# A change to a kernel

A Trainium2 kernel in Tile for eight cores. Each change is traced through the code before it is run; then its result is given, and at the end why.

## The inputs

From the reference program:

~~~python
D_MODEL = 2048
BATCH = 1
SEQ = 128
DEPTH = 1
DEC_BATCH = 1
DEC_SEQ = 256
PAST_LEN = 128
GRID_W = 64
HEAD_DIM = 128
D_MIX = D_MODEL
D_ATTN = D_MIX // 2
D_CONV = D_MIX - D_ATTN
N_HEADS = D_ATTN // HEAD_DIM
N_KV_HEADS = 2
GQA_GROUP = N_HEADS // N_KV_HEADS
D_KV = N_KV_HEADS * HEAD_DIM
CONV_WIDTH = 3
N_EXPERTS = 16
EC_CAPACITY_FACTOR = 2
D_FF_EXPERT = D_MODEL // 2
Q_BLOCK = 128
ROPE_THETA = 10000.0
RMS_EPS = 1e-6
D_IN_PROJ = D_ATTN + 2 * D_KV + 3 * D_CONV
N_MOD = 6
kernel_name = "hybrid_attn_shortconv_ec_moe_dit_step"
_drawn_inputs = setup_float32
def setup_float32(seed: int = 0) -> dict:
    key = jax.random.key(0)
    ks = jax.random.split(key, 24)
    f32 = jnp.float32
    nrm = lambda k, shape, s: jax.random.normal(k, shape, f32) * s
    d_in_s = D_MODEL ** -0.5
    return {
        "x_prompt": nrm(ks[0], (BATCH, SEQ, D_MODEL), 1.0),
        "x_sample": nrm(ks[1], (DEC_BATCH, DEC_SEQ, D_MODEL), 1.0),
        "cache_k": nrm(ks[2], (DEC_BATCH, DEPTH, PAST_LEN, N_KV_HEADS, HEAD_DIM), 1.0),
        "cache_v": nrm(ks[3], (DEC_BATCH, DEPTH, PAST_LEN, N_KV_HEADS, HEAD_DIM), 1.0),
        "c": nrm(ks[4], (DEC_BATCH, D_MODEL), 1.0),
        "c_ctx": nrm(ks[5], (D_MODEL,), 1.0),
        "w_ada": nrm(ks[6], (DEPTH, D_MODEL, N_MOD * D_MODEL), 0.5 * d_in_s),
        "b_ada": nrm(ks[7], (DEPTH, N_MOD * D_MODEL), 0.02),
        "g_norm1": 1.0 + nrm(ks[8], (DEPTH, D_MODEL), 0.02),
        "w_in": nrm(ks[9], (DEPTH, D_MODEL, D_IN_PROJ), d_in_s),
        "g_q": 1.0 + nrm(ks[10], (DEPTH, HEAD_DIM), 0.02),
        "g_k": 1.0 + nrm(ks[11], (DEPTH, HEAD_DIM), 0.02),
        "conv_w": nrm(ks[12], (DEPTH, CONV_WIDTH, D_CONV), CONV_WIDTH ** -0.5),
        "g_attn_out": 1.0 + nrm(ks[13], (DEPTH, D_ATTN), 0.02),
        "g_conv_out": 1.0 + nrm(ks[14], (DEPTH, D_CONV), 0.02),
        "w_out": nrm(ks[15], (DEPTH, D_MIX, D_MODEL), D_MIX ** -0.5),
        "g_norm2": 1.0 + nrm(ks[16], (DEPTH, D_MODEL), 0.02),
        "w_router": nrm(ks[17], (DEPTH, D_MODEL, N_EXPERTS), d_in_s),
        "w_gate": nrm(ks[18], (DEPTH, N_EXPERTS, D_MODEL, D_FF_EXPERT), d_in_s),
        "w_up": nrm(ks[19], (DEPTH, N_EXPERTS, D_MODEL, D_FF_EXPERT), d_in_s),
        "w_down": nrm(ks[20], (DEPTH, N_EXPERTS, D_FF_EXPERT, D_MODEL), D_FF_EXPERT ** -0.5),
    }
def setup_float32(seed=0):
    import zlib
    import numpy as np
    out = dict(_drawn_inputs(seed))
    spreads = {}
    factors = {'g_norm1': 2.997, 'g_q': 8.0, 'g_attn_out': 8.0, 'g_conv_out': 8.0, 'g_norm2': 8.0}
    for name, (base, spread) in spreads.items():
        noise = np.random.default_rng([zlib.crc32(name.encode()), seed]).standard_normal(out[name].shape)
        drawn = base * np.exp(spread * noise) if base else spread * noise
        out[name] = __import__('jax').numpy.asarray(drawn.astype(out[name].dtype))
    for name, factor in factors.items():
        out[name] = (out[name] * factor).astype(out[name].dtype)
    return out
def setup_inputs():
    return {k: jnp.asarray(v).astype(jnp.bfloat16) for k, v in setup_float32(0).items()}
~~~

## The kernel

This version passes the check below. Parts that the changes do not touch are left out, as marked.

~~~python
import numpy as np
import ml_dtypes
from contextlib import ExitStack
from concourse import mybir
import concourse.bass as bass
BF = mybir.dt.bfloat16
F32 = mybir.dt.float32
F16 = mybir.dt.float16
ALU = mybir.AluOpType
ACTF = mybir.ActivationFunctionType
AX = mybir.AxisListType
ALL = ("core_a", "core_b", "hbm")
GROUPS = [list(range(8))]
EPS = 1e-6
def input_shard_spec():
    return {
        "g_norm2": (None, ALL),
        "w_out": (None, None, ALL),
        "w_router": (None, ALL, None),
        "w_gate": (None, ALL, None, None),
        "w_up": (None, ALL, None, None),
        "w_down": (None, ALL, None, None),
    }
def _tables():
    bf = np.zeros((128, 128 + 32), np.float32)
    bf[:, 0:128] = np.eye(128)
    bf[:, 128:160] = np.arange(1, 33)[None, :]
    cs = np.zeros((128, 2, 256), np.float32)
# ... lines 29 to 33 left out
        cs[d, 0] = np.cos(ang)
        cs[d, 1] = np.sin(ang)
# ... lines 36 to 51 left out
def kernel(tc, ins, outs):
    nc = tc.nc
    V, S, G, T, D = nc.vector, nc.scalar, nc.gpsimd, nc.tensor, nc.sync
# ... lines 55 to 58 left out
    SYNC = mybir.DependencyInfo(mybir.DependencyClass.Sync, mybir.DependencyReason.DATA)
    with ExitStack() as es:
        P1 = es.enter_context(tc.sbuf_pool(name="p1", bufs=1))
        W = es.enter_context(tc.sbuf_pool(name="w", bufs=14))
        B12 = es.enter_context(tc.sbuf_pool(name="b12", bufs=2))
        PS = es.enter_context(tc.psum_pool(name="ps", bufs=2))
        def big(name):
            return PS.tile([128, 1024], F32, name=name, tag="big", bufs=2)
        def sm(name, shape=None, dt=F32):
            return PS.tile(shape or [128, 512], dt, name=name, tag="sm", bufs=4)
        def f3(name, shape=None, dt=F32):
            return P1.tile(shape or [128, 2, 384], dt, name=name, tag="f3", bufs=7)
        def k1(name, shape, dt=F32):
            return P1.tile(shape, dt, name=name, tag="k1", bufs=6)
        def o15(name, shape=None, dt=F32):
            return P1.tile(shape or [128, 384], dt, name=name, tag="o15", bufs=8)
        bulk = []
        DEPTH = 4
        def bulk_dma(out, in_):
            i = D.dma_start(out=out, in_=in_)
            if len(bulk) >= DEPTH:
                tc.add_manual_dep(i.ins, bulk[-DEPTH].ins.name, SYNC, reason="pace")
            bulk.append(i)
            return i
# ... lines 83 to 85 left out
        rows = P1.tile([128, 128], BF, name="rows")
        V.memset(rows[64:128, :], 0.0)
        tb = P1.tile([128, 160], BF, name="tb")
# ... lines 89 to 91 left out
        x_sb = B12.tile([128, 3, 2048], BF, name="x_sb", tag="b12")
# ... lines 93 to 100 left out
        G.dma_start(out=rows[32:48, :], in_=ins["g_norm1"].rearrange("o (k p) -> (o k) p", p=128))
        G.dma_start(out=rows[60:62, :], in_=ins["g_norm2"].rearrange("o (b p) -> (o b) p", p=128))
# ... lines 103 to 115 left out
        G.dma_start(out=rows[72:73, :], in_=ins["g_q"][:, :])
        G.dma_start(out=rows[73:74, :], in_=ins["g_k"][:, :])
        role = P1.tile([128, 8], F32, name="role")
        G.dma_start(out=role[:], in_=rl_d[bass.ds(pidg, 1), :, :].rearrange("o p f -> (o p) f"))
        fc = f3("fc", [128, 640])
        G.dma_start(out=fc[:], in_=fc_d[:])
        ck = P1.tile([128, 2, 128], BF, name="ck")
        G.dma_start(out=ck[:], in_=ins["cache_k"][0, 0])
        cv = P1.tile([128, 2, 128], BF, name="cv")
        G.dma_start(out=cv[:], in_=ins["cache_v"][0, 0])
        wr = P1.tile([128, 2, 16], BF, name="wr")
        G.dma_start(out=wr[:], in_=ins["w_router"][0].rearrange("(b p) e -> p b e", p=128))
        ident = tb[:, 0:128]
        iot = tb[:, 128:160]
        cs = fc[:, 0:512].rearrange("p (a b) -> p a b", a=2)
        rotT = fc[:, 512:640]
        wav = ins["w_ada"][0].rearrange("(k p) c -> p k c", p=128)
        def load_cols(src, off, name):
            t = W.tile([128, 16, 256], BF, name=name, tag="w")
            for h in range(4):
                bulk_dma(t[:, 4 * h : 4 * h + 4, :], src[:, 4 * h : 4 * h + 4, bass.ds(off, 256)])
            return t
# ... lines 138 to 158 left out
        wo = W.tile([128, 16, 256], BF, name="wo", tag="w")
# ... lines 160 to 164 left out
        for e in range(2):
            for nm, dst, src in (("g", wg, ins["w_gate"]), ("u", wu, ins["w_up"])):
                v = src[0, e].rearrange("(k p) f -> p k f", p=128)
                for c in range(4):
                    t = W.tile([128, 4, 1024], BF, name=f"w{nm}{e}{c}", tag="w")
# ... lines 170 to 173 left out
            for c in range(4):
                t = W.tile([128, 2, 2048], BF, name=f"wd{e}{c}", tag="w")
# ... lines 176 to 181 left out
        ones = P1.tile([128, 128], BF, name="ones")
        V.memset(ones[:], 1.0)
        onesf = P1.tile([128, 256], F32, name="onesf")
        V.memset(onesf[:], 1.0)
        epsc = P1.tile([128, 1], F32, name="epsc")
        V.memset(epsc[:], EPS)
        SC = 128 ** -0.5
        lsc = P1.tile([128, 1], F32, name="lsc")
        V.memset(lsc[:], float(np.log(SC)))
        ident16 = P1.tile([128, 128], F16, name="ident16")
        V.tensor_copy(ident16[:], ident)
        identf = P1.tile([128, 128], F32, name="identf")
        V.tensor_copy(identf[:], ident)
        affp = P1.tile([128, 2, 64], F32, name="affp")
        V.memset(affp[:], -1.0)
        hx = []
        for e in range(2):
            h_ = P1.tile([128, 8, 64], BF, name=f"hx{e}")
            V.memset(h_[:], 0.0)
            hx.append(h_)
        ss2 = P1.tile([128, 36], F32, name="ss2")
        V.memset(ss2[:], 0.0)
        def rstd_of(out, in_, n, bias=0.0):
            S.activation(out, in_, ACTF.Ln, bias=epsc[:], scale=1.0 / n)
            S.activation(out, out, ACTF.Exp, scale=-0.5, bias=bias)
        ctp = sm("ctp", [128, 128], BF)
        T.transpose(ctp[:, 0:32], rows[0:32, :], ident[0:32, 0:32])
        cnd = P1.tile([128, 2, 16], F32, name="cnd")
        cndf = cnd[:].rearrange("p a b -> p (a b)")
        V.tensor_copy(cndf, ctp[:, 0:32])
        sg = P1.tile([128, 32], F32, name="sg")
# ... lines 213 to 215 left out
        silT = P1.tile([128, 16, 2], F16, name="silT")
        V.tensor_mul(silT[:].rearrange("p k c -> p c k"), cnd[:], sg[:].rearrange("p (c k) -> p c k", c=2))
        rtp = sm("rtp", [128, 128], BF)
        T.transpose(rtp[:], rows[:, :], ident)
        cols = P1.tile([128, 128], F32, name="cols")
        V.tensor_copy(cols[:], rtp[:])
        g1n = cols[:, 32:48]
        bcol = cols[:, 48:60].rearrange("p (b j) -> p j b", b=2)
        g2n = cols[:, 60:62]
        gat = cols[:, 62:64]
        gcv = cols[:, 64:66]
        cwc = cols[:, 66:72].rearrange("p (b w) -> p w b", b=2)
        gqc = cols[:, 72:73]
        gkc = cols[:, 73:74]
        def mod_cols(js, name):
            ps = sm(name + "_ps")
            n = 0
            m = len(js)
            for j in js:
                for b in range(2):
                    for k in range(16):
                        T.matmul(
                            ps[:, n : n + 2],
                            lhsT=wa[j][:, k, b * 128 : b * 128 + 128],
                            rhs=silT[:, k, :],
                            start=(k == 0),
                            stop=(k == 15),
                        )
                    n += 2
            sb = P1.tile([128, m, 2, 2], F32, name=name)
            V.tensor_tensor(
                sb[:],
                ps[:, 0 : 4 * m].rearrange("p (m b c) -> p m b c", b=2, c=2),
                bcol[:, js[0] : js[0] + m, :].unsqueeze(3).to_broadcast([128, m, 2, 2]),
                ALU.add,
            )
            return sb
        ss1 = P1.tile([128, 3], F32, name="ss1")
        r1 = P1.tile([128, 3], F32, name="r1")
        xT = B12.tile([128, 16, 384], F16, name="xT", tag="b12")
        for t in range(3):
            junk = P1.tile([128, 2048], BF, name="xjunk", tag="ys")
            if t == 1:
                V.scalar_tensor_tensor(
                    junk[:], x_sb[:, t, :], 1.0, x_sb[:, t, :], ALU.mult, ALU.mult, accum_out=ss1[:, t : t + 1]
                )
            else:
                S.activation(junk[:], x_sb[:, t, :], ACTF.Square, accum_out=ss1[:, t : t + 1])
            rstd_of(r1[:, t : t + 1], ss1[:, t : t + 1], 2048)
            rd = P1.tile([128, 128], F16, name="rd", tag="rd", bufs=2)
            V.tensor_scalar_mul(rd[:], identf[:], r1[:, t : t + 1])
            for h in range(4):
# ... lines 268 to 278 left out
                if h % 2 == 0:
                    V.tensor_copy(o, tp[:].rearrange("p (k n) -> p k n", k=4))
                else:
                    S.copy(o, tp[:].rearrange("p (k n) -> p k n", k=4))
        mod1 = mod_cols((0, 1), "mod1")
        mods = P1.tile([128, 8, 8], F32, name="mods")
        with tc.collective(replica_groups=GROUPS, shared_outs=[mods[:]], sems=1, stream="e1") as cc:
            inc = cc.remote_dma_broadcast_einops(
                mods[:], mod1[:].rearrange("p m b c -> p (m b c)"), remote_sem=cc.sems[0], repeat="R p f -> S p R f"
            )
            cc.wait_inc(cc.sems[0], inc, acquire=[mods[:]])
        modv = mods[:].rearrange("p r (m b c) -> p r m b c", m=2, b=2)
        A1 = P1.tile([128, 8, 2, 2], F32, name="A1")
# ... lines 292 to 300 left out
        hT = B12.tile([128, 16, 384], F16, name="hT", tag="b12")
# ... lines 302 to 310 left out
                    (V if e == "V" else G).tensor_scalar(hT[:, k, sl], xT[:, k, sl], sc_, sh_, ALU.mult, ALU.add)
                n += 1
        m0, m1 = role[:, 2:3], role[:, 3:4]
        def proj_start():
            ps = big("pj")
            return ps[:].rearrange("p (b n) -> p b n", b=2)
        def proj_blk(pv, s, b):
            for k in range(16):
                T.matmul(
                    pv[:, b, 0:384],
                    lhsT=wi[s][:, k, b * 128 : b * 128 + 128],
                    rhs=hT[:, k, :],
                    start=(k == 0),
                    stop=(k == 15),
                )
        def norm_rope(src, sqin, gcol, f, nm, bias):
            sq = o15(nm + "sq", [128, 384], BF)
            S.activation(sq[:], sqin, ACTF.Square)
            ssp = sm("ssp")
            T.matmul(ssp[:, 0:384], lhsT=ones[:], rhs=sq[:], start=True, stop=True)
            rp = sm("rp")
            T.matmul(rp[:, 0:256], lhsT=rotT, rhs=src[:, 128:384], start=True, stop=True)
            rs = o15(nm + "rs")
            rstd_of(rs[:], ssp[:, 0:384], 128, bias)
            rt = o15(nm + "rt", [128, 256])
            V.tensor_tensor(rt[:], rp[:, 0:256], cs[:, 1], ALU.mult)
            G.tensor_tensor(src[:, 128:384], src[:, 128:384], cs[:, 0], ALU.mult)
            V.tensor_tensor(src[:, 128:384], src[:, 128:384], rt[:], ALU.add)
            V.tensor_tensor(f, src[:], rs[:], ALU.mult)
        pk = proj_start()
        proj_blk(pk, 1, 0)
        proj_blk(pk, 1, 1)
        kraw = f3("kraw")
        S.copy(kraw[:], pk[:, :, 0:384])
        kr = o15("kr")
        V.tensor_scalar_mul(kr[:], pk[:, 0, 0:384], m0)
        V.scalar_tensor_tensor(kr[:], pk[:, 1, 0:384], m1, kr[:], ALU.mult, ALU.add)
        ku = o15("ku")
        G.tensor_scalar_mul(ku[:], kr[:], gkc)
        pq = proj_start()
        proj_blk(pq, 0, 0)
        kf = P1.tile([128, 384], F16, name="kf")
        norm_rope(ku, kr[:], gkc, kf[:], "k", 0.0)
        qraw = f3("qraw")
        qu, qf = [], o15("qf", [128, 2, 384], F16)
        def q_blk(b):
            u = o15(f"qu{b}")
            V.tensor_scalar_mul(u[:], pq[:, b, 0:384], gqc)
            S.activation(qraw[:, b, :], pq[:, b, 0:384], ACTF.Copy, scale=role[:, 1:2])
            return u
        proj_blk(pq, 0, 1)
        u0 = q_blk(0)
        pv_ = proj_start()
        norm_rope(u0, pq[:, 0, 0:384], gqc, qf[:, 0, :], "q0", lsc[:])
        proj_blk(pv_, 2, 0)
        u1 = q_blk(1)
        norm_rope(u1, pq[:, 1, 0:384], gqc, qf[:, 1, :], "q1", lsc[:])
        vraw = f3("vraw")
        vb = o15("vb", [128, 2, 384], BF)
        S.copy(vb[:, 0, :], pv_[:, 0, 0:384])
        proj_blk(pv_, 2, 1)
        S.copy(vb[:, 1, :], pv_[:, 1, 0:384])
        V.tensor_copy(vraw[:], pv_[:, :, 0:384])
        def pick(out, a, b_, shape, nm):
            tmp = P1.tile(shape, F32, name=nm, tag="pk", bufs=2)
            V.tensor_scalar_mul(tmp[:], a, m0)
            V.scalar_tensor_tensor(out, b_, m1, tmp[:], ALU.mult, ALU.add)
        vsel = P1.tile([128, 4, 128], BF, name="vsel")
        pick(vsel[:, 3, :], cv[:, 0, :], cv[:, 1, :], [128, 128], "vtmp2")
        kcs = P1.tile([128, 128], BF, name="kcs")
# ... lines 381 to 383 left out
        kc = P1.tile([128, 128], BF, name="kc")
        V.tensor_copy(kc[:], kcp[:])
        mx = P1.tile([128, 6], F32, name="mx")
        sme = P1.tile([128, 6], F32, name="sme")
        pes, ptt = {}, {}
        units = [(h, t) for h in range(2) for t in (1, 2, 0)]
        for h, t in units:
            n = 128 if t == 0 else 384
            sp = sm("sp")
            if t == 0:
# ... lines 394 to 403 left out
            V.tensor_scalar_mul(pe[:, 0:n], pe[:, 0:n], sme[:, i : i + 1])
            pes[h, t] = pe
        vp = sm("vp", [128, 2, 3, 128], BF)
        for b in range(2):
            for t in range(3):
                T.transpose(vp[:, b, t, :], vb[:, b, t * 128 : t * 128 + 128], ident)
        vt3 = o15("vt3", [128, 3, 128])
        V.tensor_scalar_mul(vt3[:], vp[:, 0], m0)
        V.scalar_tensor_tensor(vsel[:, 0:3, :], vp[:, 1], m1, vt3[:], ALU.mult, ALU.add)
        vout = P1.tile([128, 2, 128], BF, name="vout")
        V.tensor_copy(vout[:], vp[:, :, 0, :])
        tp_ = f3("tpad", [128, 2, 392])
        G.memset(tp_[:], 0.0)
        G.tensor_mul(tp_[:, :, 1:129], kraw[:, :, 0:128], vraw[:, :, 0:128])
        G.tensor_mul(tp_[:, :, 131:387], kraw[:, :, 128:384], vraw[:, :, 128:384])
        cacc = f3("cacc", [128, 2, 388])
        ctm = f3("ctm", [128, 2, 388])
        conv = f3("conv")
        for b in range(2):
            G.tensor_scalar_mul(cacc[:, b, 0:386], tp_[:, b, 0:386], cwc[:, 0, b : b + 1])
            for w in (1, 2):
                G.tensor_scalar_mul(ctm[:, b, 0:386], tp_[:, b, w : w + 386], cwc[:, w, b : b + 1])
                G.tensor_tensor(cacc[:, b, 0:386], cacc[:, b, 0:386], ctm[:, b, 0:386], ALU.add)
            G.tensor_mul(conv[:, b, 0:128], cacc[:, b, 0:128], qraw[:, b, 0:128])
            G.tensor_mul(conv[:, b, 128:384], cacc[:, b, 130:386], qraw[:, b, 128:384])
        gsel = P1.tile([128, 2], F32, name="gsel")
        V.tensor_scalar_mul(gsel[:], gat, role[:, 0:1])
        V.scalar_tensor_tensor(gsel[:], gcv, role[:, 1:2], gsel[:], ALU.mult, ALU.add)
        mraw = f3("mraw")
        mixs = o15("mixs", [128, 2, 384], BF)
        msq = o15("msq", [128, 2, 384], BF)
        mixa = B12.tile([128, 2, 8, 384], BF, name="mixa", tag="b12")
        for h in range(2):
            pts = P1.tile([128, 4, 256], F16, name=f"pt{h}", tag="pt", bufs=2)
# ... lines 438 to 454 left out
            with tc.collective(replica_groups=GROUPS, shared_outs=[mixa[:, h]], sems=1, stream=f"e2{h}") as cc:
                inc = cc.remote_dma_broadcast_einops(
                    mixa[:, h], mixs[:, h, :], remote_sem=cc.sems[0], repeat="R p f -> S p R f"
                )
                cc.wait_inc(cc.sems[0], inc, acquire=[mixa[:, h]])
        sqp = o15("sqp", [128, 2, 128], BF)
        S.activation(sqp[:], kraw[:, :, 0:128], ACTF.Square)
        spp = sm("spp")
        T.matmul(spp[:, 0:256], lhsT=ones[:], rhs=sqp[:].rearrange("p b n -> p (b n)"), start=True, stop=True)
# ... lines 464 to 471 left out
        kout = P1.tile([128, 2, 128], BF, name="kout")
        V.tensor_copy(kout[:].rearrange("p b n -> p (b n)"), kp[:, 0:256])
        D.dma_start(out=outs[2][0, 0], in_=kout[:])
        D.dma_start(out=outs[3][0, 0], in_=vout[:])
        mod2 = mod_cols((3, 4), "mod2")
        g1c = mod_cols((2,), "g1c")
        g2c = mod_cols((5,), "g2c")
        Gc = P1.tile([128, 2, 2], F32, name="Gc")
        V.scalar_tensor_tensor(
            Gc[:], mod2[:, 1], 1.0, g2n.unsqueeze(2).to_broadcast([128, 2, 2]), ALU.add, ALU.mult
        )
        wrf = P1.tile([128, 2, 16], F32, name="wrf")
        G.tensor_copy(wrf[:], wr[:])
        wrG = P1.tile([128, 2, 2, 16], F32, name="wrG")
        for b in range(2):
            for c in range(2):
                G.tensor_scalar_mul(wrG[:, b, c, :], wrf[:, b, :], Gc[:, b, c : c + 1])
        shb = f3("shb", [128, 2, 2, 128])
        G.tensor_copy(
            shb[:].rearrange("p b c n -> p (b c) n"),
            mod2[:, 0].rearrange("p b c -> p (b c)").unsqueeze(2).to_broadcast([128, 4, 128]),
        )
        sq_ps = sm("ssq")
        for c in range(2):
            for b in range(2):
                T.matmul(
                    sq_ps[:, 4 + c * 16 : 20 + c * 16],
                    lhsT=shb[:, b, c, :],
                    rhs=wrf[:, b, :],
                    start=(b == 0),
                    stop=(b == 1),
                )
        for t in range(3):
            for b in range(2):
                T.matmul(
                    sq_ps[:, t : t + 1],
                    lhsT=msq[:, b, t * 128 : t * 128 + 128],
                    rhs=ones[:, 0:1],
                    start=(b == 0),
                    stop=(b == 1),
                )
        V.tensor_copy(ss2[:, 0:3], sq_ps[:, 0:3])
        V.tensor_copy(ss2[:, 4:36], sq_ps[:, 4:36])
        ssa = P1.tile([128, 8, 36], F32, name="ssa")
        with tc.collective(replica_groups=GROUPS, shared_outs=[ssa[:]], sems=1, stream="e2s") as cc:
            inc = cc.remote_dma_broadcast_einops(ssa[:], ss2[:], remote_sem=cc.sems[0], repeat="R p f -> S p R f")
            cc.wait_inc(cc.sems[0], inc, acquire=[ssa[:]])
        xop = sm("xop", [128, 2, 3, 128], BF)
        for b in range(2):
            for t in range(3):
# ... lines 522 to 524 left out
        sa = P1.tile([128, 2, 3], F32, name="sa")
# ... lines 526 to 528 left out
        ra = P1.tile([128, 2, 3], F32, name="ra")
        rstd_of(ra[:], sa[:], 1024)
        rg = [f3("rg0"), f3("rg1")]
        for g in range(2):
            rb = sm("rb")
            for t in range(3):
                dg = P1.tile([128, 128], F32, name="dg", tag="pk", bufs=2)
                V.tensor_scalar_mul(dg[:], identf[:], ra[:, g, t : t + 1])
                T.matmul(rb[:, t * 128 : t * 128 + 128], lhsT=onesf[:, 0:128], rhs=dg[:], start=True, stop=True)
            for b in range(2):
                for c, sl in ((0, slice(0, 128)), (1, slice(128, 384))):
                    S.activation(rg[g][:, b, sl], rb[:, sl], ACTF.Copy, scale=g1c[:, 0, b, c : c + 1])
        pw = [big("pw0"), big("pw1")]
        for h in range(2):
            for b in range(2):
                for r in range(8):
                    g = r // 4
                    T.matmul(
                        pw[b][:, g * 512 : g * 512 + 384],
                        lhsT=wo[:, 2 * r + h, b * 128 : b * 128 + 128],
                        rhs=mixa[:, h, r, :],
                        start=(h == 0 and r % 4 == 0),
                        stop=(h == 1 and r % 4 == 3),
                    )
        x1T = f3("x1T")
        sqx = f3("sqx")
        for b in range(2):
            ta = o15(f"ta{b}")
            tc_ = o15(f"tc{b}")
            V.tensor_tensor(ta[:], pw[b][:, 0:384], rg[0][:, b, :], ALU.mult)
            G.tensor_tensor(ta[:], ta[:], xoT[:, b, :], ALU.add)
            V.tensor_tensor(tc_[:], pw[b][:, 512:896], rg[1][:, b, :], ALU.mult)
            V.tensor_tensor(x1T[:, b, :], ta[:], tc_[:], ALU.add)
            S.activation(sqx[:, b, :], x1T[:, b, :], ACTF.Square)
        oh = B12.tile([128, 3, 16, 64], F16, name="oh", tag="b12")
        G.memset(oh[:], 0.0)
        lg = sm("lg")
        for t in range(3):
            c = 0 if t == 0 else 1
            for b in range(2):
                T.matmul(
                    lg[:, t * 17 : t * 17 + 16],
                    lhsT=x1T[:, b, t * 128 : t * 128 + 128],
                    rhs=wrG[:, b, c, :],
                    start=(b == 0),
                    stop=(b == 1),
                )
        for t in range(3):
            for b in range(2):
                T.matmul(
                    lg[:, t * 17 + 16 : t * 17 + 17],
                    lhsT=sqx[:, b, t * 128 : t * 128 + 128],
                    rhs=onesf[:, 0:1],
                    start=(b == 0),
                    stop=(b == 1),
                )
        s3 = P1.tile([128, 51], F32, name="s3")
        V.tensor_copy(s3[:], lg[:, 0:51])
        r3 = o15("r3", [128, 8, 51])
        with tc.collective(replica_groups=GROUPS, shared_outs=[r3[:]], sems=1, stream="e3") as cc:
            inc = cc.remote_dma_broadcast_einops(r3[:], s3[:], remote_sem=cc.sems[0], repeat="R p f -> S p R f")
            cc.wait_inc(cc.sems[0], inc, acquire=[r3[:]])
        x1 = P1.tile([128, 3, 256], F32, name="x1")
        for t in range(3):
            xp1 = sm("x1p")
            for b in range(2):
                T.transpose(xp1[:, b * 128 : b * 128 + 128], x1T[:, b, t * 128 : t * 128 + 128], identf[:])
            S.copy(x1[:, t, :], xp1[:, 0:256])
        shs = P1.tile([128, 32], F32, name="shs")
        V.tensor_reduce(shs[:], ssa[:, :, 4:36].rearrange("p r f -> p f r"), AX.X, ALU.add)
        l3 = P1.tile([128, 51], F32, name="l3")
        V.tensor_reduce(l3[:], r3[:].rearrange("p r f -> p f r"), AX.X, ALU.add)
        l3v = l3[:].rearrange("p (t f) -> p t f", t=3)
        r2 = P1.tile([128, 3], F32, name="r2")
        rstd_of(r2[:], l3v[:, :, 16], 2048)
        x1n = o15("x1n", [128, 3, 256], F16)
        aff = P1.tile([128, 3, 16], F32, name="aff")
        for t in range(3):
# ... lines 607 to 610 left out
            G.tensor_scalar_mul(x1n[:, t, :], x1[:, t, :], r2[:, t : t + 1])
        am = P1.tile([128, 3], F32, name="am")
# ... lines 613 to 628 left out
        m8 = P1.tile([64, 4, 8], F32, name="m8")
        V.max(out=m8[:, 0, :], in_=aps[0:64, 0:256])
        V.match_replace(out=wk[0][:], in_to_replace=m8[:, 0, :], in_values=aps[0:64, 0:256], imm_value=-2.0)
        V.max(out=m8[:, 1, :], in_=wk[0][:])
        V.match_replace(out=wk[1][:], in_to_replace=m8[:, 1, :], in_values=wk[0][:], imm_value=-2.0)
# ... lines 634 to 646 left out
        rk = P1.tile([128, 3, 16], BF, name="rk")
# ... lines 648 to 683 left out
        with tc.collective(replica_groups=GROUPS, shared_outs=[xr[:]], sems=1, stream="e5") as cc:
# ... lines 685 to 689 left out
            )
            cc.wait_inc(cc.sems[0], inc, acquire=[xr[:]])
        affv = [affp[:, 0, 0:16], affp[:, 0, 32:48], affp[:, 1, 32:48]]
        st = B12.tile([128, 8, 384], F16, name="st", tag="b12")
        for t in range(3):
            G.tensor_tensor(oh[:, t], oh[:, t], affv[t].unsqueeze(2).to_broadcast([128, 16, 64]), ALU.mult)
            tp = sm("stp", [128, 8, 128], F16)
            for r in range(8):
                T.transpose(tp[:, r, :], oh[:, t, 2 * r : 2 * r + 2, :].rearrange("p e s -> p (e s)"), ident16[:])
            S.copy(st[:, :, t * 128 : t * 128 + 128], tp[:])
        g2b = P1.tile([128, 2, 256], F32, name="g2b", tag="pt", bufs=2)
        gps = sm("gps")
        for c in range(2):
            for b in range(2):
                dg = P1.tile([128, 128], F32, name="dg2", tag="pk", bufs=2)
                V.tensor_scalar_mul(dg[:], identf[:], g2c[:, 0, b, c : c + 1])
                T.matmul(
                    gps[:, c * 256 + b * 128 : c * 256 + b * 128 + 128],
                    lhsT=onesf[:, 0:128],
                    rhs=dg[:],
                    start=True,
                    stop=True,
                )
        S.copy(g2b[:].rearrange("p c n -> p (c n)"), gps[:])
        ys = P1.tile([128, 2048], BF, name="ys", tag="ys")
        for e in range(2):
# ... lines 716 to 755 left out
            V.tensor_copy(ys[sl, 0:1024], yp[0][sl, :])
            S.copy(ys[sl, 1024:2048], yp[1][sl, :])
        yr = W.tile([128, 8, 256], BF, name="yr", tag="w")
        with tc.collective(replica_groups=GROUPS, shared_outs=[yr[:]], sems=1, stream="e6") as cc:
# ... lines 760 to 764 left out
            )
            cc.wait_inc(cc.sems[0], inc, acquire=[yr[:]])
        fin = o15("fin", [128, 3, 256], BF)
        for t in range(3):
# ... lines 769 to 777 left out
        ev = B12.tile([128, 3, 8, 256], BF, name="ev", tag="b12")
        with tc.collective(replica_groups=GROUPS, shared_outs=[ev[:]], sems=1, stream="e7") as cc:
            inc = cc.remote_dma_broadcast_einops(ev[:], fin[:], remote_sem=cc.sems[0], repeat="R p t c -> S p t R c")
            cc.wait_inc(cc.sems[0], inc, acquire=[ev[:]])
        D.dma_start(out=outs[0][0], in_=ev[:, 0].rearrange("p r c -> p (r c)"))
        D.dma_start(
# ... lines 784 to 787 left out
~~~

## The check

Each version is built for the chip and then run in the instruction-level simulator with its race detector on. The run must end, and the outputs must be finite and agree with the reference within bounds. A version can fail by a data race, a semaphore race, a deadlock, NaN or inf, wrong values, a read of memory that it has not written, or a refusal by the build. The simulator fills memory that was never written with NaN and refuses most reads of bytes that still belong to an earlier tile. Tile gives a tile its slot at its first write; tiles of one tag take their slots in the order in which the code first writes them, while other ready work may be reordered; a deadlock over slots is found when the kernel is built. The race detector takes semaphore waits and drains, with what follows from them, as order. Queue order serves between TensorE's matmuls and transposes, except in the row-tile case below; on another engine it does not order a compute instruction's write after an earlier compute instruction's read, whatever the distance. It also counts as data races, when nothing orders them, two engines on one PSUM bank and 32-partition quadrant, reads included; two matmuls from different row tiles of one tiling mode into one bank and quadrant; and two Pool instructions in which different Q7 cores both read or both write the same 16 partitions, the cores being counted from each operand's start partition. A wait on an engine's compute instruction covers its earlier compute instructions. Most reads of SBUF or PSUM bytes last written under another tensor's name are refused, padding included.

## Change 1, to the kernel above

~~~diff
--- before.py
+++ after.py
@@ -215,18 +215,6 @@
         V.reciprocal(sg[:], sg[:])
         silT = P1.tile([128, 16, 2], F16, name="silT")
         V.tensor_mul(silT[:].rearrange("p k c -> p c k"), cnd[:], sg[:].rearrange("p (c k) -> p c k", c=2))
-        rtp = sm("rtp", [128, 128], BF)
-        T.transpose(rtp[:], rows[:, :], ident)
-        cols = P1.tile([128, 128], F32, name="cols")
-        V.tensor_copy(cols[:], rtp[:])
-        g1n = cols[:, 32:48]
-        bcol = cols[:, 48:60].rearrange("p (b j) -> p j b", b=2)
-        g2n = cols[:, 60:62]
-        gat = cols[:, 62:64]
-        gcv = cols[:, 64:66]
-        cwc = cols[:, 66:72].rearrange("p (b w) -> p w b", b=2)
-        gqc = cols[:, 72:73]
-        gkc = cols[:, 73:74]
         def mod_cols(js, name):
             ps = sm(name + "_ps")
             n = 0
@@ -254,12 +242,13 @@
         r1 = P1.tile([128, 3], F32, name="r1")
         xT = B12.tile([128, 16, 384], F16, name="xT", tag="b12")
         for t in range(3):
-            junk = P1.tile([128, 2048], BF, name="xjunk", tag="ys")
             if t == 1:
+                junk = W.tile([128, 2048], BF, name="xjunk1", tag="w")
                 V.scalar_tensor_tensor(
                     junk[:], x_sb[:, t, :], 1.0, x_sb[:, t, :], ALU.mult, ALU.mult, accum_out=ss1[:, t : t + 1]
                 )
             else:
+                junk = P1.tile([128, 2048], BF, name="xjunk", tag="ys")
                 S.activation(junk[:], x_sb[:, t, :], ACTF.Square, accum_out=ss1[:, t : t + 1])
             rstd_of(r1[:, t : t + 1], ss1[:, t : t + 1], 2048)
             rd = P1.tile([128, 128], F16, name="rd", tag="rd", bufs=2)
@@ -280,6 +269,18 @@
                     V.tensor_copy(o, tp[:].rearrange("p (k n) -> p k n", k=4))
                 else:
                     S.copy(o, tp[:].rearrange("p (k n) -> p k n", k=4))
+        rtp = sm("rtp", [128, 128], BF)
+        T.transpose(rtp[:], rows[:, :], ident)
+        cols = P1.tile([128, 128], F32, name="cols")
+        V.tensor_copy(cols[:], rtp[:])
+        g1n = cols[:, 32:48]
+        bcol = cols[:, 48:60].rearrange("p (b j) -> p j b", b=2)
+        g2n = cols[:, 60:62]
+        gat = cols[:, 62:64]
+        gcv = cols[:, 64:66]
+        cwc = cols[:, 66:72].rearrange("p (b w) -> p w b", b=2)
+        gqc = cols[:, 72:73]
+        gkc = cols[:, 73:74]
         mod1 = mod_cols((0, 1), "mod1")
         mods = P1.tile([128, 8, 8], F32, name="mods")
         with tc.collective(replica_groups=GROUPS, shared_outs=[mods[:]], sems=1, stream="e1") as cc:
@@ -323,9 +324,11 @@
                     start=(k == 0),
                     stop=(k == 15),
                 )
-        def norm_rope(src, sqin, gcol, f, nm, bias):
+        def norm_sq(sqin, nm):
             sq = o15(nm + "sq", [128, 384], BF)
             S.activation(sq[:], sqin, ACTF.Square)
+            return sq
+        def norm_rope(src, sq, f, nm, bias):
             ssp = sm("ssp")
             T.matmul(ssp[:, 0:384], lhsT=ones[:], rhs=sq[:], start=True, stop=True)
             rp = sm("rp")
@@ -333,46 +336,46 @@
             rs = o15(nm + "rs")
             rstd_of(rs[:], ssp[:, 0:384], 128, bias)
             rt = o15(nm + "rt", [128, 256])
+            G.tensor_tensor(src[:, 128:384], src[:, 128:384], cs[:, 0], ALU.mult)
             V.tensor_tensor(rt[:], rp[:, 0:256], cs[:, 1], ALU.mult)
-            G.tensor_tensor(src[:, 128:384], src[:, 128:384], cs[:, 0], ALU.mult)
             V.tensor_tensor(src[:, 128:384], src[:, 128:384], rt[:], ALU.add)
             V.tensor_tensor(f, src[:], rs[:], ALU.mult)
         pk = proj_start()
         proj_blk(pk, 1, 0)
         proj_blk(pk, 1, 1)
+        kr = o15("kr")
+        S.activation(kr[:], pk[:, 0, 0:384], ACTF.Copy, scale=m0)
+        V.scalar_tensor_tensor(kr[:], pk[:, 1, 0:384], m1, kr[:], ALU.mult, ALU.add)
         kraw = f3("kraw")
         S.copy(kraw[:], pk[:, :, 0:384])
-        kr = o15("kr")
-        V.tensor_scalar_mul(kr[:], pk[:, 0, 0:384], m0)
-        V.scalar_tensor_tensor(kr[:], pk[:, 1, 0:384], m1, kr[:], ALU.mult, ALU.add)
         ku = o15("ku")
-        G.tensor_scalar_mul(ku[:], kr[:], gkc)
+        V.tensor_scalar_mul(ku[:], kr[:], gkc)
+        ksq = norm_sq(kr[:], "k")
         pq = proj_start()
         proj_blk(pq, 0, 0)
         kf = P1.tile([128, 384], F16, name="kf")
-        norm_rope(ku, kr[:], gkc, kf[:], "k", 0.0)
+        norm_rope(ku, ksq, kf[:], "k", 0.0)
         qraw = f3("qraw")
-        qu, qf = [], o15("qf", [128, 2, 384], F16)
+        qf = o15("qf", [128, 2, 384], F16)
         def q_blk(b):
             u = o15(f"qu{b}")
+            sq = norm_sq(pq[:, b, 0:384], f"q{b}")
             V.tensor_scalar_mul(u[:], pq[:, b, 0:384], gqc)
             S.activation(qraw[:, b, :], pq[:, b, 0:384], ACTF.Copy, scale=role[:, 1:2])
-            return u
+            return u, sq
         proj_blk(pq, 0, 1)
         u0 = q_blk(0)
         pv_ = proj_start()
-        norm_rope(u0, pq[:, 0, 0:384], gqc, qf[:, 0, :], "q0", lsc[:])
         proj_blk(pv_, 2, 0)
         u1 = q_blk(1)
-        norm_rope(u1, pq[:, 1, 0:384], gqc, qf[:, 1, :], "q1", lsc[:])
-        vraw = f3("vraw")
+        norm_rope(*u0, qf[:, 0, :], "q0", lsc[:])
         vb = o15("vb", [128, 2, 384], BF)
         S.copy(vb[:, 0, :], pv_[:, 0, 0:384])
         proj_blk(pv_, 2, 1)
+        norm_rope(*u1, qf[:, 1, :], "q1", lsc[:])
         S.copy(vb[:, 1, :], pv_[:, 1, 0:384])
-        V.tensor_copy(vraw[:], pv_[:, :, 0:384])
         def pick(out, a, b_, shape, nm):
-            tmp = P1.tile(shape, F32, name=nm, tag="pk", bufs=2)
+            tmp = P1.tile(shape, F32, name=nm, tag="pk", bufs=4)
             V.tensor_scalar_mul(tmp[:], a, m0)
             V.scalar_tensor_tensor(out, b_, m1, tmp[:], ALU.mult, ALU.add)
         vsel = P1.tile([128, 4, 128], BF, name="vsel")
@@ -383,13 +386,20 @@
         T.transpose(kcp[:], kcs[:], ident)
         kc = P1.tile([128, 128], BF, name="kc")
         V.tensor_copy(kc[:], kcp[:])
+        tp_ = f3("tpad", [128, 2, 392])
+        G.memset(tp_[:], 0.0)
+        V.tensor_mul(tp_[:, :, 1:129], kraw[:, :, 0:128], pv_[:, :, 0:128])
+        V.tensor_mul(tp_[:, :, 131:387], kraw[:, :, 128:384], pv_[:, :, 128:384])
         mx = P1.tile([128, 6], F32, name="mx")
         sme = P1.tile([128, 6], F32, name="sme")
-        pes, ptt = {}, {}
+        pes = {}
         units = [(h, t) for h in range(2) for t in (1, 2, 0)]
+        spb = None
         for h, t in units:
             n = 128 if t == 0 else 384
-            sp = sm("sp")
+            if h == 1 and t == 1:
+                spb = big("spb")
+            sp = sm("sp") if h == 0 or t == 0 else spb[:, (t - 1) * 512 : t * 512]
             if t == 0:
                 T.matmul(sp[:, 0:128], lhsT=qf[:, h, 0:128], rhs=kf[:, 0:128], start=True, stop=True)
             else:
@@ -403,29 +413,53 @@
             V.reciprocal(sme[:, i : i + 1], sme[:, i : i + 1])
             V.tensor_scalar_mul(pe[:, 0:n], pe[:, 0:n], sme[:, i : i + 1])
             pes[h, t] = pe
-        vp = sm("vp", [128, 2, 3, 128], BF)
+        vp = big("vp")[:, 0:384].bitcast(BF).rearrange("p (b t n) -> p b t n", b=2, t=3)
         for b in range(2):
             for t in range(3):
                 T.transpose(vp[:, b, t, :], vb[:, b, t * 128 : t * 128 + 128], ident)
         vt3 = o15("vt3", [128, 3, 128])
-        V.tensor_scalar_mul(vt3[:], vp[:, 0], m0)
+        S.activation(vt3[:], vp[:, 0], ACTF.Copy, scale=m0)
         V.scalar_tensor_tensor(vsel[:, 0:3, :], vp[:, 1], m1, vt3[:], ALU.mult, ALU.add)
         vout = P1.tile([128, 2, 128], BF, name="vout")
-        V.tensor_copy(vout[:], vp[:, :, 0, :])
-        tp_ = f3("tpad", [128, 2, 392])
-        G.memset(tp_[:], 0.0)
-        G.tensor_mul(tp_[:, :, 1:129], kraw[:, :, 0:128], vraw[:, :, 0:128])
-        G.tensor_mul(tp_[:, :, 131:387], kraw[:, :, 128:384], vraw[:, :, 128:384])
+        S.copy(vout[:], vp[:, :, 0, :])
         cacc = f3("cacc", [128, 2, 388])
-        ctm = f3("ctm", [128, 2, 388])
         conv = f3("conv")
         for b in range(2):
-            G.tensor_scalar_mul(cacc[:, b, 0:386], tp_[:, b, 0:386], cwc[:, 0, b : b + 1])
+            S.activation(cacc[:, b, 0:386], tp_[:, b, 0:386], ACTF.Copy, scale=cwc[:, 0, b : b + 1])
             for w in (1, 2):
-                G.tensor_scalar_mul(ctm[:, b, 0:386], tp_[:, b, w : w + 386], cwc[:, w, b : b + 1])
-                G.tensor_tensor(cacc[:, b, 0:386], cacc[:, b, 0:386], ctm[:, b, 0:386], ALU.add)
+                V.scalar_tensor_tensor(
+                    cacc[:, b, 0:386], tp_[:, b, w : w + 386], cwc[:, w, b : b + 1], cacc[:, b, 0:386], ALU.mult, ALU.add
+                )
             G.tensor_mul(conv[:, b, 0:128], cacc[:, b, 0:128], qraw[:, b, 0:128])
             G.tensor_mul(conv[:, b, 128:384], cacc[:, b, 130:386], qraw[:, b, 128:384])
+        mod2 = mod_cols((3, 4), "mod2")
+        g1c = mod_cols((2,), "g1c")
+        Gc = P1.tile([128, 2, 2], F32, name="Gc")
+        V.scalar_tensor_tensor(
+            Gc[:], mod2[:, 1], 1.0, g2n.unsqueeze(2).to_broadcast([128, 2, 2]), ALU.add, ALU.mult
+        )
+        wrf = P1.tile([128, 2, 16], F32, name="wrf")
+        G.tensor_copy(wrf[:], wr[:])
+        wrG = P1.tile([128, 2, 2, 16], F32, name="wrG")
+        for b in range(2):
+            for c in range(2):
+                G.tensor_scalar_mul(wrG[:, b, c, :], wrf[:, b, :], Gc[:, b, c : c + 1])
+        shb = f3("shb", [128, 2, 2, 128])
+        G.tensor_copy(
+            shb[:].rearrange("p b c n -> p (b c) n"),
+            mod2[:, 0].rearrange("p b c -> p (b c)").unsqueeze(2).to_broadcast([128, 4, 128]),
+        )
+        sh_ps = sm("shp")
+        for c in range(2):
+            for b in range(2):
+                T.matmul(
+                    sh_ps[:, 4 + c * 16 : 20 + c * 16],
+                    lhsT=shb[:, b, c, :],
+                    rhs=wrf[:, b, :],
+                    start=(b == 0),
+                    stop=(b == 1),
+                )
+        V.tensor_copy(ss2[:, 4:36], sh_ps[:, 4:36])
         gsel = P1.tile([128, 2], F32, name="gsel")
         V.tensor_scalar_mul(gsel[:], gat, role[:, 0:1])
         V.scalar_tensor_tensor(gsel[:], gcv, role[:, 1:2], gsel[:], ALU.mult, ALU.add)
@@ -457,6 +491,21 @@
                     mixa[:, h], mixs[:, h, :], remote_sem=cc.sems[0], repeat="R p f -> S p R f"
                 )
                 cc.wait_inc(cc.sems[0], inc, acquire=[mixa[:, h]])
+        sq_ps = sm("ssq")
+        for t in range(3):
+            for b in range(2):
+                T.matmul(
+                    sq_ps[:, t : t + 1],
+                    lhsT=msq[:, b, t * 128 : t * 128 + 128],
+                    rhs=ones[:, 0:1],
+                    start=(b == 0),
+                    stop=(b == 1),
+                )
+        V.tensor_copy(ss2[:, 0:3], sq_ps[:, 0:3])
+        ssa = P1.tile([128, 8, 36], F32, name="ssa")
+        with tc.collective(replica_groups=GROUPS, shared_outs=[ssa[:]], sems=1, stream="e2s") as cc:
+            inc = cc.remote_dma_broadcast_einops(ssa[:], ss2[:], remote_sem=cc.sems[0], repeat="R p f -> S p R f")
+            cc.wait_inc(cc.sems[0], inc, acquire=[ssa[:]])
         sqp = o15("sqp", [128, 2, 128], BF)
         S.activation(sqp[:], kraw[:, :, 0:128], ACTF.Square)
         spp = sm("spp")
@@ -473,49 +522,6 @@
         V.tensor_copy(kout[:].rearrange("p b n -> p (b n)"), kp[:, 0:256])
         D.dma_start(out=outs[2][0, 0], in_=kout[:])
         D.dma_start(out=outs[3][0, 0], in_=vout[:])
-        mod2 = mod_cols((3, 4), "mod2")
-        g1c = mod_cols((2,), "g1c")
-        g2c = mod_cols((5,), "g2c")
-        Gc = P1.tile([128, 2, 2], F32, name="Gc")
-        V.scalar_tensor_tensor(
-            Gc[:], mod2[:, 1], 1.0, g2n.unsqueeze(2).to_broadcast([128, 2, 2]), ALU.add, ALU.mult
-        )
-        wrf = P1.tile([128, 2, 16], F32, name="wrf")
-        G.tensor_copy(wrf[:], wr[:])
-        wrG = P1.tile([128, 2, 2, 16], F32, name="wrG")
-        for b in range(2):
-            for c in range(2):
-                G.tensor_scalar_mul(wrG[:, b, c, :], wrf[:, b, :], Gc[:, b, c : c + 1])
-        shb = f3("shb", [128, 2, 2, 128])
-        G.tensor_copy(
-            shb[:].rearrange("p b c n -> p (b c) n"),
-            mod2[:, 0].rearrange("p b c -> p (b c)").unsqueeze(2).to_broadcast([128, 4, 128]),
-        )
-        sq_ps = sm("ssq")
-        for c in range(2):
-            for b in range(2):
-                T.matmul(
-                    sq_ps[:, 4 + c * 16 : 20 + c * 16],
-                    lhsT=shb[:, b, c, :],
-                    rhs=wrf[:, b, :],
-                    start=(b == 0),
-                    stop=(b == 1),
-                )
-        for t in range(3):
-            for b in range(2):
-                T.matmul(
-                    sq_ps[:, t : t + 1],
-                    lhsT=msq[:, b, t * 128 : t * 128 + 128],
-                    rhs=ones[:, 0:1],
-                    start=(b == 0),
-                    stop=(b == 1),
-                )
-        V.tensor_copy(ss2[:, 0:3], sq_ps[:, 0:3])
-        V.tensor_copy(ss2[:, 4:36], sq_ps[:, 4:36])
-        ssa = P1.tile([128, 8, 36], F32, name="ssa")
-        with tc.collective(replica_groups=GROUPS, shared_outs=[ssa[:]], sems=1, stream="e2s") as cc:
-            inc = cc.remote_dma_broadcast_einops(ssa[:], ss2[:], remote_sem=cc.sems[0], repeat="R p f -> S p R f")
-            cc.wait_inc(cc.sems[0], inc, acquire=[ssa[:]])
         xop = sm("xop", [128, 2, 3, 128], BF)
         for b in range(2):
             for t in range(3):
@@ -529,61 +535,75 @@
         ra = P1.tile([128, 2, 3], F32, name="ra")
         rstd_of(ra[:], sa[:], 1024)
         rg = [f3("rg0"), f3("rg1")]
+        pw = [[sm(f"pw{b}{g}") for g in range(2)] for b in range(2)]
+        def wout(b, g, h):
+            for r in range(4 * g, 4 * g + 4):
+                T.matmul(
+                    pw[b][g][:, 0:384],
+                    lhsT=wo[:, 2 * r + h, b * 128 : b * 128 + 128],
+                    rhs=mixa[:, h, r, :],
+                    start=(h == 0 and r % 4 == 0),
+                    stop=(h == 1 and r % 4 == 3),
+                )
+        for b in range(2):
+            for g in range(2):
+                wout(b, g, 0)
+        rb = big("rb")
         for g in range(2):
-            rb = sm("rb")
             for t in range(3):
-                dg = P1.tile([128, 128], F32, name="dg", tag="pk", bufs=2)
+                dg = P1.tile([128, 128], F32, name="dg", tag="pk", bufs=4)
                 V.tensor_scalar_mul(dg[:], identf[:], ra[:, g, t : t + 1])
-                T.matmul(rb[:, t * 128 : t * 128 + 128], lhsT=onesf[:, 0:128], rhs=dg[:], start=True, stop=True)
+                T.matmul(
+                    rb[:, g * 512 + t * 128 : g * 512 + t * 128 + 128],
+                    lhsT=onesf[:, 0:128],
+                    rhs=dg[:],
+                    start=True,
+                    stop=True,
+                )
             for b in range(2):
-                for c, sl in ((0, slice(0, 128)), (1, slice(128, 384))):
-                    S.activation(rg[g][:, b, sl], rb[:, sl], ACTF.Copy, scale=g1c[:, 0, b, c : c + 1])
-        pw = [big("pw0"), big("pw1")]
-        for h in range(2):
-            for b in range(2):
-                for r in range(8):
-                    g = r // 4
-                    T.matmul(
-                        pw[b][:, g * 512 : g * 512 + 384],
-                        lhsT=wo[:, 2 * r + h, b * 128 : b * 128 + 128],
-                        rhs=mixa[:, h, r, :],
-                        start=(h == 0 and r % 4 == 0),
-                        stop=(h == 1 and r % 4 == 3),
+                for c, lo, hi in ((0, 0, 128), (1, 128, 384)):
+                    S.activation(
+                        rg[g][:, b, lo:hi], rb[:, g * 512 + lo : g * 512 + hi], ACTF.Copy, scale=g1c[:, 0, b, c : c + 1]
                     )
         x1T = f3("x1T")
-        sqx = f3("sqx")
+        sqx = o15("sqx", [128, 2, 384], BF)
         for b in range(2):
             ta = o15(f"ta{b}")
             tc_ = o15(f"tc{b}")
-            V.tensor_tensor(ta[:], pw[b][:, 0:384], rg[0][:, b, :], ALU.mult)
+            wout(b, 0, 1)
+            V.tensor_tensor(ta[:], pw[b][0][:, 0:384], rg[0][:, b, :], ALU.mult)
             G.tensor_tensor(ta[:], ta[:], xoT[:, b, :], ALU.add)
-            V.tensor_tensor(tc_[:], pw[b][:, 512:896], rg[1][:, b, :], ALU.mult)
+            wout(b, 1, 1)
+            V.tensor_tensor(tc_[:], pw[b][1][:, 0:384], rg[1][:, b, :], ALU.mult)
             V.tensor_tensor(x1T[:, b, :], ta[:], tc_[:], ALU.add)
             S.activation(sqx[:, b, :], x1T[:, b, :], ACTF.Square)
         oh = B12.tile([128, 3, 16, 64], F16, name="oh", tag="b12")
         G.memset(oh[:], 0.0)
-        lg = sm("lg")
-        for t in range(3):
-            c = 0 if t == 0 else 1
-            for b in range(2):
+        s3 = P1.tile([128, 51], F32, name="s3")
+        s3a = P1.tile([128, 51], F32, name="s3a")
+        for b in range(2):
+            lg = sm("lg")
+            for t in range(3):
+                c = 0 if t == 0 else 1
                 T.matmul(
                     lg[:, t * 17 : t * 17 + 16],
                     lhsT=x1T[:, b, t * 128 : t * 128 + 128],
                     rhs=wrG[:, b, c, :],
-                    start=(b == 0),
-                    stop=(b == 1),
-                )
-        for t in range(3):
-            for b in range(2):
+                    start=True,
+                    stop=True,
+                )
+            for t in range(3):
                 T.matmul(
                     lg[:, t * 17 + 16 : t * 17 + 17],
                     lhsT=sqx[:, b, t * 128 : t * 128 + 128],
-                    rhs=onesf[:, 0:1],
-                    start=(b == 0),
-                    stop=(b == 1),
-                )
-        s3 = P1.tile([128, 51], F32, name="s3")
-        V.tensor_copy(s3[:], lg[:, 0:51])
+                    rhs=ones[:, 0:1],
+                    start=True,
+                    stop=True,
+                )
+            if b == 0:
+                V.tensor_copy(s3a[:], lg[:, 0:51])
+            else:
+                V.tensor_tensor(s3[:], lg[:, 0:51], s3a[:], ALU.add)
         r3 = o15("r3", [128, 8, 51])
         with tc.collective(replica_groups=GROUPS, shared_outs=[r3[:]], sems=1, stream="e3") as cc:
             inc = cc.remote_dma_broadcast_einops(r3[:], s3[:], remote_sem=cc.sems[0], repeat="R p f -> S p R f")
@@ -594,6 +614,21 @@
             for b in range(2):
                 T.transpose(xp1[:, b * 128 : b * 128 + 128], x1T[:, b, t * 128 : t * 128 + 128], identf[:])
             S.copy(x1[:, t, :], xp1[:, 0:256])
+        g2c = mod_cols((5,), "g2c")
+        g2b = P1.tile([128, 2, 256], F32, name="g2b", tag="pt", bufs=2)
+        gps = sm("gps")
+        for c in range(2):
+            for b in range(2):
+                dg = P1.tile([128, 128], F32, name="dg2", tag="pk", bufs=4)
+                V.tensor_scalar_mul(dg[:], identf[:], g2c[:, 0, b, c : c + 1])
+                T.matmul(
+                    gps[:, c * 256 + b * 128 : c * 256 + b * 128 + 128],
+                    lhsT=onesf[:, 0:128],
+                    rhs=dg[:],
+                    start=True,
+                    stop=True,
+                )
+        S.copy(g2b[:].rearrange("p c n -> p (c n)"), gps[:])
         shs = P1.tile([128, 32], F32, name="shs")
         V.tensor_reduce(shs[:], ssa[:, :, 4:36].rearrange("p r f -> p f r"), AX.X, ALU.add)
         l3 = P1.tile([128, 51], F32, name="l3")
@@ -608,7 +643,7 @@
             V.scalar_tensor_tensor(
                 aff[:, t, :], l3v[:, t, 0:16], r2[:, t : t + 1], shs[:, c * 16 : c * 16 + 16], ALU.mult, ALU.add
             )
-            G.tensor_scalar_mul(x1n[:, t, :], x1[:, t, :], r2[:, t : t + 1])
+            S.mul(x1n[:, t, :], x1[:, t, :], r2[:, t : t + 1])
         am = P1.tile([128, 3], F32, name="am")
         V.tensor_reduce(am[:], aff[:], AX.X, ALU.max)
         V.tensor_tensor(aff[:], aff[:], am[:].unsqueeze(2).to_broadcast([128, 3, 16]), ALU.subtract)
@@ -697,20 +732,6 @@
             for r in range(8):
                 T.transpose(tp[:, r, :], oh[:, t, 2 * r : 2 * r + 2, :].rearrange("p e s -> p (e s)"), ident16[:])
             S.copy(st[:, :, t * 128 : t * 128 + 128], tp[:])
-        g2b = P1.tile([128, 2, 256], F32, name="g2b", tag="pt", bufs=2)
-        gps = sm("gps")
-        for c in range(2):
-            for b in range(2):
-                dg = P1.tile([128, 128], F32, name="dg2", tag="pk", bufs=2)
-                V.tensor_scalar_mul(dg[:], identf[:], g2c[:, 0, b, c : c + 1])
-                T.matmul(
-                    gps[:, c * 256 + b * 128 : c * 256 + b * 128 + 128],
-                    lhsT=onesf[:, 0:128],
-                    rhs=dg[:],
-                    start=True,
-                    stop=True,
-                )
-        S.copy(g2b[:].rearrange("p c n -> p (c n)"), gps[:])
         ys = P1.tile([128, 2048], BF, name="ys", tag="ys")
         for e in range(2):
             res = []
@@ -753,8 +774,9 @@
                         start=(f == 0),
                         stop=(f == 7),
                     )
-            V.tensor_copy(ys[sl, 0:1024], yp[0][sl, :])
-            S.copy(ys[sl, 1024:2048], yp[1][sl, :])
+            for i in range(2):
+                V.tensor_copy(ys[sl, i * 1024 : i * 1024 + 512], yp[i][sl, 0:512])
+                S.copy(ys[sl, i * 1024 + 512 : i * 1024 + 1024], yp[i][sl, 512:1024])
         yr = W.tile([128, 8, 256], BF, name="yr", tag="w")
         with tc.collective(replica_groups=GROUPS, shared_outs=[yr[:]], sems=1, stream="e6") as cc:
             inc = cc.remote_dma_broadcast_einops(
~~~

### Trace

1. The hunks in order:
 - `rtp` (tag "sm") and `cols` move behind the xT loop.
 - The t == 1 square junk changes from P1 tag "ys" to `W.tile(..., name="xjunk1", tag="w")`, 14 slots.
 - `norm_rope` is split into `norm_sq` plus the rest; o15 order changes. `kr` is started by ScalarE, `ku` moves to VectorE.
 - `vraw` goes; `tpad` is formed by VectorE from `pv_` in PSUM. "pk" bufs go from 2 to 4.
 - Scores of h = 1, t = 1, 2 use `spb` (big); `vp` becomes a big tile viewed as BF.
 - The convolution uses ScalarE and VectorE; `ctm` goes.
 - mod2, g1c, wrG, shb and the shift matmuls move ahead of the attention output; e2s moves ahead of kout.
 - `pw` becomes four sm tiles, `rb` one big tile.
 - `sqx` becomes BF in o15; `lg` is made per b and added through `s3a`.
 - g2c moves down and g2b up, both to after e3; x1n goes to ScalarE; ys evacuation is split by halves.

2. `cols` move. Readers are `g1n`, `bcol` in `mod_cols`, `g2n`, `gat`, `gcv`, `cwc`, `gqc`, `gkc`. The first call is `mod_cols((0, 1), "mod1")`, printed after the new place. The xT loop reads `identf`, `r1`, `x_sb`. Nothing printed reads cols early. Closed.

3. Junk tile, by tag "w". The pool is `W = ... bufs=14`. A weight tile holds 16·256·2 = 8192 bytes; the junk's 2048·2 = 4096 fits a slot. Where does it stand in the tag's order?
 - `mod_cols` uses `wa[j]` for j = 0..5: 6 tiles. `wi[s]` for s = 0, 1, 2: 3 tiles. `wo`: 1. Sum 10.
 - The `for e in range(2)` loop: e = 0 makes wg00..wg03, wu00..wu03, then wd00..wd03, 12 tiles; e = 1 makes 12 more. Sum 34.
 - `xjunk1` is the 35th, and `yr` the 36th.
 The loading lines (170 to 173, 176 to 181) are left out; the loop variable `t` is reused in each trip and `bulk_dma` is the loading helper, so the natural reading is that each tile is loaded in its trip, ahead of the xT loop.

4. Does a free slot exist when `xjunk1` is first written? Tiles of one tag take slots in code order, so the junk's turn comes after tile 34 (wd13) has its slot. Tiles 1 to 14 (six wa, three wi, wo, wg00..wg03) fill the pool. Tile 15 (wu00) needs a release among them. For 34 tiles to have slots, 20 must have been released; for the 35th, 21.
 - Non-expert tiles supply at most 10 releases. At least 11 must come from expert weights, whose readers are the expert matmuls.
 - Even the first of the 10 is unavailable: `wa[0]`, `wa[1]` are read in mod1, which can run early and release 2; the other `wa` readers depend only on silT and bcol. But `wi` reads multiply by `hT`, and `hT` comes from `xT`.

5. Does `xT` need the junk instruction? For t = 1, `V.scalar_tensor_tensor(junk[:], ..., accum_out=ss1[:, t : t + 1])` writes junk and ss1[:, 1] together. Then `rstd_of(r1[:, 1:2], ss1[:, 1:2], 2048)`, `rd` from `r1[:, 1:2]`, and the transposed products into xT for t = 1 (inner lines left out). `hT` is `xT` scaled, over 384 columns. `proj_blk` reads `hT[:, k, :]`, all three blocks. So wi, wo, the router, xr and the expert matmuls follow from the junk instruction.
 The chain: xjunk1 write → needs wd13 slotted → needs expert tiles released → needs expert matmuls → needs xr and routing → needs k, q, v → needs hT → needs r1[:, 1] → needs xjunk1 write. That is a cycle.

6. Could the scheduler pass the junk ahead, as other ready work? The reorder freedom does not extend to first writes of one tag. Could the old kernel have the same shape? There junk sat in "ys", one slot: t = 0 junk, t = 1 junk, t = 2 junk, then `ys` late, each released by its single accessor, no weight ahead of it. `yr` in "w" comes behind the weights but nothing in the expert work needs it, so it closes no cycle. Only the new tile sits last in order and first in need.

7. PSUM "big", 2 slots: pk, pq, pv_, spb, vp, rb. pv_ waits for pk's readers, spb for pq's (qraw, qu, sq), vp for pv_'s, the last being the two `tp_` products, issued before the units. No cycle. `vp` is 384·4 = 1536 bytes, equal to 2·3·128·2, inside one bank. Closed.

8. PSUM "sm", 4 slots: pw00..pw11 take all four after xop; nothing in sm is requested until `lg`, since rb is big. lg for b = 0 needs one of the four; pw00 is released by its VectorE product. Each accumulation group keeps its own bank across h = 0 and h = 1, so no start clears another's bits. Per-b `lg` groups are single matmuls with start and stop, at disjoint columns, and the sum is in SBUF. Closed.

9. "o15", 8 slots: x_own, kr, ku, ksq, krs, krt, q0sq, qu0; then q1sq takes a slot that kr frees after ku and ksq. Around q1, x_own, q0sq, qu0, q1sq, qu1, q0rs, q0rt and qf make 8; vb and q1rs wait for q0's work only. No cycle. "f3", 7 slots: fc, kraw, qraw, tpad, cacc, conv, shb are seven; mraw takes fc's slot after the last `cs` and `rotT` reads. Closed.

10. Operands: VectorE products take one PSUM input each (kraw from SBUF with `pv_`), within the Trainium skill's PSUM page limit of one. GpSimd instructions touch SBUF only. `sqx` BF pairs with `ones` BF. `cacc` in place keeps the same range on each side.

11. g2c after e3 keeps `wa[5]` longer; its reader needs only silT and bcol, so that adds no cycle.

12. Weighing: the only fault is the slot cycle of steps 3 to 5. It does not depend on timing, and slot deadlocks are found when the kernel is built, before any race or value. The remaining doubt is the unprinted loading lines. The forecast is a deadlock over tag "w", at `xjunk1`.

Verdict before the run: it deadlocks (chance of passing: 6 in 100).

### Result

The version deadlocked.

~~~text
concourse.bass_interp.DeadlockException: Deadlock detected!
Tile wu00_214 (needed by I-215, InstDMACopy from kernel.py::78) is waiting for a slot of tag 'w' of pool 'w' (bufs=14); all of that tag's slots are held by wa0_141, wa1_146, wa2_179, wa3_169, wa4_174, wa5_189, wg00_194, wg01_199, wg02_204, wg03_209, wi0_156, wi1_151, wi2_161, wo_184.
If the tiles on a line above must be live at the same time, raise bufs= for their tag or give some of them another tag.
Core 0, ins I-220, InstDMACopy from kernel.py::78 deadlocked waiting for instruction I-215, InstDMACopy from kernel.py::78 to complete in instruction I-220
Core 0, ins I-221, InstDMACopy from kernel.py::78 deadlocked waiting for instruction I-216, InstDMACopy from kernel.py::78 to complete in instruction I-221
Core 0, ins I-226, InstDMACopy from kernel.py::78 deadlocked waiting for instruction I-220, InstDMACopy from kernels/tile_own_d6
~~~

## Trying a fix

Steps 3 to 5 found it: `wu00` is tile 15 of tag "w", and the fourteen named holders fill bufs=14. `xjunk1`, tile 35, waits behind it, while the holders' release waits on xT. Tag "ys" has no weights ahead and needs no new space.

~~~diff
--- before.py
+++ after.py
@@ -244,5 +244,5 @@
         for t in range(3):
             if t == 1:
-                junk = W.tile([128, 2048], BF, name="xjunk1", tag="w")
+                junk = P1.tile([128, 2048], BF, name="xjunk1", tag="ys")
                 V.scalar_tensor_tensor(
                     junk[:], x_sb[:, t, :], 1.0, x_sb[:, t, :], ALU.mult, ALU.mult, accum_out=ss1[:, t : t + 1]
~~~

The junk of t = 1 now waits only for the square of t = 0, as in the passing kernel, so `r1`, `xT`, `rtp` and the readers of the fourteen weights can proceed. The slot size of "ys" stays 4096 bytes and no tile is added. The remaining risk is a second fault hidden by the deadlock, in the reordered "sm", "big", "f3" or "o15" tiles or in left-out lines; the printed counts show none. Chance of passing: 83 in 100.

The patched version passed the check.

The patched version passed, so the deadlock went with this one line; it was not run on a chip. The patch cures the fault. It gives up the separate tile: the three squares again write one "ys" slot in turn. The forecast says the t = 1 junk "waits only for the square of t = 0"; its instruction also waits for `x_sb`. That `xjunk1` is tile 35 rests on the left-out loading lines.

## Why change 1 failed

The rule that decides the case is that tiles of one tag are first written in code order; it is one of the stated rules of Tile. Before the change the junk used tag "ys", with no weight ahead of it. After it, the junk's turn in tag "w" comes behind `wu00`, which waits for a slot. The junk's instruction also writes `ss1`, so `xT` cannot be completed without it.

On a chip. The build stops while the instructions are being ordered, so no program exists and nothing reaches a chip.

The trace in hindsight. Steps 3 to 5 decided it.

Step 4 is false in "which can run early and release 2". The message lists `wa0` and `wa1` among the holders, so neither had been released. The matmuls of `mod1` write an "sm" tile that stands behind the `xT` loop in both versions. The likely reason, resting on the left-out lines of that loop, is that the loop's `tp` tiles are "sm" tiles too, and that those of t = 1 are waiting for `rd`, hence for the junk's instruction. For the same reason "depend only on silT and bcol" is false of the other `wa` readers.

Step 6 is false in "Only the new tile sits last in order": by step 3 `yr` comes after it.

Step 11 is false in "its reader needs only silT and bcol". The matmuls that read `wa[5]` also need an "sm" slot, and that tile comes after the `lg` tiles in the tag's order. Its conclusion stands, since, apart from the junk's wait, none of the tiles before it needs an expert weight.

Step 12 places the deadlock "at `xjunk1`"; the message names `wu00` as the tile that waits.

Steps 3 and 4 rested on left-out loading lines. The message settles the 14 holders and `wu00` as the first waiter; the pass of the patched version bears out that the junk closed the cycle.

To carry over. When a scratch tile moves into a tag shared with prefetched weights, count the tiles requested before it. Then check whether the releases it needs depend on its own instruction, accumulator output included.
